# A change to a kernel

A Trainium2 kernel in raw Bass. Each change is traced through the code before it is run; then its result is given, and at the end why.

## The inputs

From the reference program:

~~~python
D_MODEL = 2048
BATCH = 1
SEQ = 256
DEPTH = 1
HEAD_DIM = 128
ATTN_Q_HEADS = 8
ATTN_KV_HEADS = 2
ATTN_GROUP = ATTN_Q_HEADS // ATTN_KV_HEADS
WINDOW = 128
ATTN_BLOCK = 128
ROPE_THETA = 10000.0
RET_HEADS = 8
RET_QK_DIM = 128
RET_V_DIM = 256
RET_CHUNK = 128
PEER_HEADS = 8
PEER_N_KEYS = 128
PEER_N_EXPERTS = PEER_N_KEYS * PEER_N_KEYS
PEER_TOPK = 16
PEER_KEY_DIM = 256
PEER_HALF_DIM = PEER_KEY_DIM // 2
PEER_TOKEN_BLOCK = 128
NORM_EPS = 1e-6
ATTN_Q_W = ATTN_Q_HEADS * HEAD_DIM
ATTN_KV_W = ATTN_KV_HEADS * HEAD_DIM
RET_QK_W = RET_HEADS * RET_QK_DIM
RET_V_W = RET_HEADS * RET_V_DIM
IN_WIDTHS = (ATTN_Q_W, ATTN_KV_W, ATTN_KV_W, RET_QK_W, RET_QK_W, RET_V_W, RET_V_W, D_MODEL, D_MODEL)
IN_WIDTH = ATTN_Q_W + 2 * ATTN_KV_W + 2 * RET_QK_W + 2 * RET_V_W + 2 * D_MODEL
D_MIX = D_MODEL
ATT_HEADS = (D_MIX // 2) // HEAD_DIM
D_ATT = ATT_HEADS * HEAD_DIM
D_RNN = D_MIX - D_ATT
RNN_BLOCKS = 8
RNN_BLOCK = D_RNN // RNN_BLOCKS
CONV_WIDTH = 4
LRU_C = 8.0
def setup_inputs(seed=0):
    out = dict(first_inputs(seed))
    for name, value in second_inputs(seed + 1).items():
        if name != "x":
            out[name + "_2"] = value
    return out
def setup_inputs(seed=0):
    import zlib
    import numpy as np
    out = dict(_drawn_inputs(seed))
    spreads = {}
    factors = {'attn_sinks': 3.276,
     'mix_norm_2': 3.021,
     'b_forget_2': 3.424,
     'q_norm_2': 8.0,
     'k_norm_2': 4.865,
     'b_rec_gate_2': 21.521,
     'b_in_gate_2': 8.0,
     'ple_norm_2': 64.0,
     'ffn_norm_2': 6.499}
    for name, (base, spread) in spreads.items():
        noise = np.random.default_rng([zlib.crc32(name.encode()), seed]).standard_normal(out[name].shape)
        drawn = base * np.exp(spread * noise) if base else spread * noise
        out[name] = __import__('jax').numpy.asarray(drawn.astype(out[name].dtype))
    for name, factor in factors.items():
        out[name] = (out[name] * factor).astype(out[name].dtype)
    return out
~~~

## The kernel

This version passes the check below. Parts that the changes do not touch are left out, as marked.

~~~python
import concourse.bass as bass
from concourse import mybir
from contextlib import ExitStack
P = 128
D = 2048
T2 = 2
KC = D // P
CH = 512
SLOTS = 4
UNIT = 4096
HEADS = 8
HD = 128
EXPERTS = 32
DE = 256
CAP = 64
# ... lines 16 to 24 left out
GATE_A, GATE_R = P1W, P1W + D
Q2, K2, V2, RN2, P2W = 0, 1024, 2048, 3072, 4096
W2_F, W2_RX, W2_RG = 3072, 3080, 4104
DOWN_ROWS = 3
def order_of_units():
    order = [("in", u) for u in range(30)]
    gates = [[("gate", 0, n, which, half) for which in range(2) for half in range(2)] for n in range(4)]
# ... lines 32 to 42 stand in the diff
    return order + [("ple", j) for j in range(8)]
IN1 = [(QA, 1024), (KA, 512), (QR, 1024), (KR, 1024), (VR, 1024), (VR + 1024, 1024), (GR, 1024), (GR + 1024, 1024)]
SETS = 15
# ... lines 46 to 64 stand in the diff
        spare = [3] if 12 <= n < P else [4] if n >= P else []
        ring = [0, 1, 2] + spare
        b = min(ring, key=lambda b: seen.get(b, (-1, 0))[0])
        earlier, count = seen.get(b, (None, 0))
        rows.append((b, earlier, count + 1))
        seen[b] = (n, count + 1)
    return rows
UP_ROWS = rows_of_up()
# ... lines 73 to 84 left out
CHUNK_E = [("rx", 0), ("rx", 1), ("q", 0), ("q", 1), ("k", 0), ("k", 1), ("rg", 0), ("rg", 1),
           ("v", 0), ("v", 1)]
def steps_of_first_block():
    after = {3: [("rope", 0)], 4: [("x1",)], 5: [("rope", 1)], 6: [("tr", QA, QA, 1024)], 7: [("tr", KA, KA, 256)],
             9: [("S", 0), ("S", 1)], 11: [("T", 0), ("T", 1)], 12: [("V", 0), ("V", 1)], 13: [("rope", 2)],
             14: [("rope", 3)], 16: [("tr", QR, QR, 1024)], 18: [("tr", KR, KR, 1024)], 20: [("gains",)]}
# ... lines 91 to 93 left out
def steps_beside_picks():
    pe, act, dve = {}, {}, {}
# ... lines 96 to 107 stand in the diff
        put(pe, x + 3, "keys", 0, c)
        put(act, x + 4, "keys", 0, c)
# ... lines 110 to 118 stand in the diff
    put(dve, x + 2, "rope1", 0)
    put(pe, x + 3, "turn_in1", 0, QA, 6)
# ... lines 121 to 163 left out
        put(act, y + j // 2 * 2 + 1, "turn_ret", j)
    at = y + 4
# ... lines 166 to 175 stand in the diff
            elif name == "att":
                put(dve, x + 1, "weigh", c)
            elif name == "ret":
# ... lines 179 to 188 left out
            else:
                y = x + 2 * (c // 2)
                put(act, y + 1, "query", 1, c)
# ... lines 192 to 195 left out
        if name == "mix":
            put(dve, x + 4, "sum1", 1)
            put(act, x + 5, "root1", 1)
# ... lines 199 to 205 stand in the diff
        put(act, start - 2, "root2", t)
        if t == 1:
# ... lines 208 to 210 left out
            put(pe, start - 3, "route", 0, range(KC))
# ... lines 212 to 216 left out
        put(dve, start - 1, "rstd2", t)
        for i, key in enumerate([key for key in ORDER if key[:2] == ("in2", t)]):
# ... lines 219 to 227 stand in the diff
        put(dve, start + 1 + 3 * hop, "soft2", t)
        for c in range(6):
            put(act, x[c] + hop, "in2", t, c)
        for j in range(2):
            put(pe, x[j] + hop + 1, "turn_rx", t, j)
            put(act, x[j] + 2 * hop + 1, "turn_rx", t, j)
        y = x[1] + 3 * hop + 1
        put(dve, y, "conv", t)
        y += 2
        for g in range(2):
            put(pe, y + g * (1 + hop), "gates2", t, g)
            put(act, y + g * (1 + hop) + hop, "gates2", t, g)
        y += 1 + hop
        put(pe, y + hop + 1, "sums", t)
        put(act, y + 2 * hop + 1, "sums", t)
        put(dve, y + 2 * hop + 1, "sums", t)
        z = y + 2 * hop if t == 0 else start + 10
        put(act, z, "lru1", t)
        put(dve, z + hop, "lru1", t)
        put(act, z + 2 * hop, "lru2", t)
        put(dve, z + 3 * hop, "lru2", t)
        for w in range(2):
            y = x[3 + 2 * w]
            put(dve, y + 2 * hop, "qk1", t, w)
            put(act, y + 3 * hop, "qk", t, w)
            put(dve, y + 4 * hop, "qk2", t, w)
            put(pe, y + 4 * hop + 1, "turn_qk", t, w)
            put(act, y + 5 * hop + 1, "turn_qk", t, w)
        y += 5 * hop + 2
        for c in (6, 7):
            put(act, x[c] + hop, "in2", t, c)
        for j in range(2):
            r = max(y, x[6 + j] + hop + 1)
            put(pe, r, "turn_rg", t, j)
            put(dve, r + hop, "turn_rg", t, j)
        for c in (8, 9):
            put(act, max(x[c] + hop, r + 2 * hop), "in2", t, c)
# ... lines 265 to 277 left out
        else:
            a = max(y, r - 1, x[9] - 2)
            for g in range(2):
# ... lines 281 to 286 left out
                put(act, a + g + 1, "T", n)
# ... lines 288 to 294 stand in the diff
                put(pe, y + 1, "turn3", 1, c)
                put(dve, y, "turn3", 1, c)
                put(pe, y + 2, "route", 1, range(4 * c, 4 * c + 4))
        put(dve, y + 3 * hop, "sum3", t)
        put(act, y + 4 * hop, "root3", t)
        put(dve, y + 5 * hop, "rstd3", t)
    ticks = max(pe) + 1
    return pe, act, dve, fifth, ticks
def two_blocks(nc, A, consts, out):
# ... lines 304 to 309 left out
    with ctx:
# ... lines 311 to 314 left out
        H = sb("H", [P, T2, D])
        XT = sb("XT", [P, T2, D])
        XS = sb("XS", [P, T2, D])
        W = sb("W", [P, SLOTS, UNIT])
# ... lines 319 to 322 left out
        WR = sb("WR", [P, KC, 36])
        WF = sb("WF", [P, KC, 8])
# ... lines 325 to 327 left out
        GP = sb("GP", [P, KC])
# ... lines 329 to 341 left out
        P1 = big[:, 0:2 * P1W].rearrange("p (t n) -> p t n", t=2)
        KDEC = big[:, 15360:16384].rearrange("p (h d) -> p h d", h=8)
        IN = big[:, 18432:18688].rearrange("p (b c) -> p b c", b=2)
        STATE = P1[:, 1, GR:GR + D].rearrange("p (h e) -> p h e", h=8)
# ... lines 346 to 364 left out
        P2 = big[:, 0:12288].rearrange("p (t n) -> p t n", t=2)[:, :, 0:P2W]
# ... lines 366 to 383 left out
        XTE = XS[:, :, :].rearrange("p b (k s) -> p b k s", k=KC)
# ... lines 385 to 442 left out
        bank = [ctx.enter_context(nc.psum_tensor(f"bank{i}", [P, CH], f32)) for i in range(8)]
        w_loaded = [sem(f"w_loaded{s}") for s in range(SLOTS)]
        w_used = sem("w_used")
# ... lines 446 to 466 left out
        mixed, turned1, kept1, sums_ready, root_ready, inverted = (
            sem(n) for n in ("mixed", "turned1", "kept1", "sums_ready", "root_ready", "inverted"))
# ... lines 469 to 502 left out
        gu_loaded = [sem(f"gu_loaded{s}") for s in range(SLOTS)]
# ... lines 504 to 506 left out
        ple_loaded, up_done, out_ready, out_stored = (
# ... lines 508 to 514 stand in the diff
            return D if key[1] == 1 and key[0] in WIDE else 1024 if key[0] in ("in2", "out2") and key[1] == 0 else CH
# ... lines 516 to 522 stand in the diff
            return W[:, half_slot(half, e), :].rearrange("p (g n) -> p g n", g=2)
        def packed(k):
# ... lines 525 to 527 left out
        def down_row(n):
            b = n % DOWN_ROWS
            return W[:, 2 + b // 2, (b % 2) * D:(b % 2 + 1) * D]
        def up_row(n):
            b = UP_ROWS[n][0]
            return (W[:, 3, D:2 * D], XS[:, 0, :], XS[:, 1, :], XT[:, 0, :], XT[:, 1, :])[b]
# ... lines 534 to 549 left out
        def query_out(t, c):
            return bank[4 + (c if t else c % 2)]
# ... lines 552 to 565 left out
        def att(n):
            if n < 2:
                return P1, QA, KA, VA, SM1[:, n, :, :], PT1[:, n:n + 1, :]
            return (P1, QA, KA, VA, SMQ, PTQ) if n < 4 else (P2, Q2, K2, V2, SM, PT)
        @block.sync
        def _(sp):
            w_in, w_ab, w_rb, w_out = A["w_in"][0], A["w_attn_branch"][0], A["w_ret_branch"][0], A["w_out"][0]
            w_q, w2, w_out2, w_pg = A["w_peer_query"][0], A["w_in_2"][0], A["w_out_2"][0], A["w_ple_gate_2"][0]
            col = {"q": Q2, "k": K2, "v": V2, "rx": W2_RX, "rg": W2_RG}
            def rows(w, half, c):
                return w.rearrange("(k p) n -> p k n", p=P)[:, 8 * half:8 * half + 8, ds(c, CH)]
            wide_from = {"gate_a": w_in[:, GATE_A:GATE_A + D], "gate_r": w_in[:, GATE_R:GATE_R + D], "att": w_ab,
                         "ret": w_rb, "mix": w_out, "query": w_q}
# ... lines 579 to 595 stand in the diff
                    return rows(w_in, key[4], (GATE_R if key[3] else GATE_A) + CH * key[2])
                if kind == "att":
                    return rows(w_ab, 0, CH * key[2])
                if kind == "ret":
# ... lines 600 to 607 stand in the diff
                if kind == "out2":
                    return rows(w_out2, key[3], CH * key[2])
                return rows(w_pg, key[1] % 2, CH * (key[1] // 2))
            def load(i):
                if EARLIER[i] is not None:
                    sp.wait_ge(w_used, EARLIER[i] + 1)
                sp.dma_start(slot(i, columns(ORDER[i])), source(ORDER[i])).then_inc(w_loaded[SLOT[i]], 16)
# ... lines 615 to 629 left out
            for i in range(9, INDEX["mix", 0, 0, 0]):
                load(i)
            sp.wait_ge(ret_kept, HEADS)
# ... lines 633 to 648 stand in the diff
            sp.wait_ge(added_dve, len(BY_DVE))
            for i in range(INDEX["in2", 1, 1, 0], UG):
# ... lines 651 to 655 left out
            def load_half(half, e, expert):
                to = half_of(half, e)
                loaded = gu_loaded[half_slot(half, e)]
                run = slice(half * D, (half + 1) * D)
# ... lines 660 to 663 left out
            for half in range(2):
                for e in range(2):
                    sp.wait_ge(w_used, UG - 3 + 2 * half + e)
# ... lines 667 to 693 left out
            for j in range(8):
                if j < SLOTS:
                    sp.wait_ge(gu_loaded[SLOT[UG + j]], n_rounds * (32 * PAIRS) + 32)
# ... lines 697 to 703 left out
        def _(pool):
            pool.wait_ge(w_used, 2)
# ... lines 706 to 718 left out
            pool.wait_ge(w_used, 8)
# ... lines 720 to 724 left out
            pool.wait_ge(w_used, INDEX["query", 0, 1, 0])
            pool.wait_ge(merged, 4)
            pool.wait_ge(keys_turned, 2)
            for n in range(PICKS):
# ... lines 729 to 735 left out
                b, earlier, _ = UP_ROWS[n]
                if earlier in BY_DVE:
                    pool.wait_ge(added_dve, DVE_COUNT[earlier] + 1)
# ... lines 739 to 745 stand in the diff
            n_rounds = pool.value_load(rounds[0:1, 0:1], min_val=1, max_val=MAX_ROUNDS)
            with pool.Fori(0, n_rounds) as r:
# ... lines 748 to 765 left out
        def _(pe):
            turns = 0
            def xt(k, t):
                return XT[:, t, k * P:(k + 1) * P]
            def turn_raw():
                for k in range(KC):
# ... lines 772 to 778 left out
            def unit_in(u):
# ... lines 780 to 782 left out
                pe.wait_ge(w_loaded[SLOT[u]], LANDED[u])
                for k in range(8):
                    if q == 0 and k % 4 == 0:
                        pe.wait_ge(xt_act if k else xt_dve, half + 1)
                    mm = pe.matmul(bank[q % 4][:, :], xt(8 * half + k, 0), slot(u)[:, k, :],
                                   start=half == 0 and k == 0, stop=half == 1 and k == 7)
                mm.then_inc(w_used, 1)
# ... lines 790 to 797 stand in the diff
                    last = pe.transpose(out[:, b * P:(b + 1) * P], src[:, b * P:(b + 1) * P], ident)
                return last
            def gate_unit(n, which, half):
# ... lines 801 to 805 left out
                unit(("gate", 0, n, which, half), gate_out(gi)[:, :], lambda k: xt(8 * half + k, 0), half == 0, half == 1)
            def att_unit(n):
# ... lines 808 to 813 left out
                unit(("att", 0, n), bank[branch_bank(n)][:, :], lambda k: P1[:, 0, QA + k * P:QA + (k + 1) * P], True, True)
            def ret_unit(n, half):
                unit(("ret", 0, n, half), bank[branch_bank(n) + 1][:, :],
# ... lines 817 to 820 left out
            def bank_free(name, c):
# ... lines 822 to 826 left out
                elif name in ("gate_r", "att"):
                    pe.wait_ge(gate_kept, 8 + 4 * (name == "att") + c + 1)
                elif name == "ret":
                    pe.wait_ge(weighed, c + 1)
                elif name == "mix":
                    pe.wait_ge(merged_kept, 4 + c + 1)
# ... lines 833 to 853 stand in the diff
                if half == 0 and c < 2:
# ... lines 855 to 859 left out
                unit(("mix", 0, c, half), mix_out(0, c)[:, :],
                     lambda k: P1[:, 0, GR + (8 * half + k) * P:GR + (8 * half + k + 1) * P], half == 0, half == 1)
            def turn1(t, c):
                pe.wait_ge(mixed, 4 * t + c + 1)
                if t == 0 and c >= 2:
                    pe.wait_ge(kept1, c - 1)
                elif t == 0:
# ... lines 867 to 881 stand in the diff
                    pe.wait_ge(qt_kept, c)
                elif t == 0:
                    pe.wait_ge(kept1, 4)
# ... lines 885 to 895 left out
            def route(t, ks):
                for k in ks:
                    mm = pe.matmul(bank[4 if t == 0 else 6][:, 0:36], xt(k, t), WR[:, k, :], start=k == 0, stop=k == KC - 1)
                if ks[-1] == KC - 1:
                    mm.then_inc(routed, 1)
            def turn(src, n):
# ... lines 902 to 907 left out
                for c in range(0, n, CH):
# ... lines 909 to 913 left out
                    last.then_inc(turned, 1)
# ... lines 915 to 921 stand in the diff
                    if j == 0 and g == 0:
# ... lines 923 to 925 left out
                    for k in range(ks):
                        mm = pe.matmul(bank[4 + c][:, :], xt(ks * j + k, 1), slot(i, width)[:, k, c * CH:(c + 1) * CH],
                                       start=j == 0 and k == 0, stop=ks * j + k == KC - 1)
                mm.then_inc(w_used, 1)
# ... lines 930 to 977 left out
            def scores(n):
                nonlocal scored_so_far
                buf, cq, ck, _, _, _ = att(n)
# ... lines 981 to 1011 left out
            def turn_probs(n):
                _, _, _, _, sm, _ = att(n)
# ... lines 1014 to 1021 left out
            def values(n):
                buf, _, _, cv, _, pt = att(n)
# ... lines 1024 to 1120 left out
            turn(GR, D)
# ... lines 1122 to 1138 left out
            for c in range(1, 4):
                mix_unit(c, 0)
                turn1(0, c - 1)
# ... lines 1142 to 1149 stand in the diff
                pe.wait_ge(x2_ready, t + 1)
                if t == 1:
                    pe.wait_ge(out2_added, 4)
                    pe.wait_ge(attn_kept, 6)
                turn_four(bank[c], H[:, t, c * CH:(c + 1) * CH]).then_inc(turned2, 1)
            def paired_unit(key, lhs, first, last):
# ... lines 1156 to 1173 stand in the diff
                        pe.wait_ge(out2_added, 2)
# ... lines 1175 to 1183 stand in the diff
                elif c >= 2 and half == 0:
                    pe.wait_ge(in2_kept, 10 + c - 1)
                unit(("in2", 1, c, half), bank[c % 2][:, :], lambda k: xt(8 * half + k, 1), half == 0, half == 1)
            def out2_unit(c, half):
# ... lines 1188 to 1195 left out
                at = RN2 if half else Q2
                unit(("out2", 1, c, half), out2_out(1, c)[:, :], lambda k: P2[:, 1, at + k * P:at + (k + 1) * P],
                     half == 1, half == 0)
            def forget_gate(t):
                pe.wait_ge(kept2, 4 * t + 4)
                for k in range(KC):
                    mm = pe.matmul(bank[2][:, 0:8], xt(k, t), WF[:, k, :], start=k == 0, stop=k == KC - 1)
                mm.then_inc(fl_done, 1)
            def turn_rx(t, j):
# ... lines 1205 to 1207 left out
                at = RN2 + j * CH
                turn_four(bank[3 - j], P2[:, t, at:at + CH]).then_inc(rx_turned, 1)
# ... lines 1210 to 1228 left out
            def turn_qk(t, w):
# ... lines 1230 to 1232 left out
                for j in range(2):
# ... lines 1234 to 1236 left out
                    turn_four(bank[2 + j], P2[:, t, at:at + CH]).then_inc(qk_turned, 1)
            def turn_rg(t, j):
                pe.wait_ge(in2_kept, 10 * t + 7 + j)
                pe.wait_ge(qk_kept, 4 * t + 3 + j)
                at = RN2 + j * CH
                turn_four(bank[2 + j], P2[:, t, at:at + CH]).then_inc(rg_turned, 1)
# ... lines 1243 to 1252 left out
            for n in range(TICKS):
# ... lines 1254 to 1256 left out
                if n in BY_PE:
                    m = PE_COUNT[n]
                    b, _, count = UP_ROWS[n]
                    pe.wait_ge(up_in[b], 16 * count)
# ... lines 1261 to 1265 left out
                for kind, *what in BESIDE_PE.get(n, ()):
                    if kind in WIDE and what[0] == 1:
# ... lines 1268 to 1282 left out
                    elif kind == "query":
                        query_unit(*what[1:])
# ... lines 1285 to 1292 left out
                    elif kind == "out2":
# ... lines 1294 to 1314 left out
                    elif kind == "route":
                        t, ks = what
                        pe.wait_ge(kept3, 4 * t + ks[-1] // 4 + 1)
                        if t == 1 and ks[0] == 0:
                            pe.wait_ge(probs_kept, 8)
                        route(t, ks)
# ... lines 1321 to 1333 left out
            for k in range(KC):
# ... lines 1335 to 1350 left out
            with pe.Fori(0, n_rounds) as r:
                with pe.Fori(0, PAIRS // 2) as i:
                    for p in range(2):
# ... lines 1354 to 1356 left out
                        for half in range(2):
                            for e in range(2):
                                pe.wait_ge(gu_loaded[half_slot(half, e)], r * (32 * PAIRS) + i * 64 + 32 * (p + 1))
                            for k in range(8):
                                for e in range(2):
                                    lo, hi = e * CAP, (e + 1) * CAP
                                    mm = pe.matmul(bank[2][lo:hi, :], XTE[:, p, 8 * half + k, lo:hi], moving(half, e, k),
# ... lines 1364 to 1378 left out
                        for n in range(4):
                            for f in range(2):
                                for e in range(2):
                                    lo, hi = e * CAP, (e + 1) * CAP
                                    mm = pe.matmul(bank[4 + n][lo:hi, :], HIDT[:, p, f, lo:hi], WD[:, e, f, n * CH:(n + 1) * CH],
# ... lines 1384 to 1397 left out
            for n in range(4):
# ... lines 1399 to 1407 left out
                for j in range(2):
                    u = UG + 2 * n + j
                    pe.wait_ge(w_loaded[SLOT[u]], LANDED[u])
                    for t in range(T2):
                        for k in range(8):
                            if n == 0 and t == 0:
                                pe.wait_ge(xt_dve if k % 2 else xt_act, 4 + (8 * j + k) // 2 + 1)
                            mm = pe.matmul(bank[2 * (n % 2) + t][:, :], xt(8 * j + k, t), slot(u)[:, k, :],
                                           start=j == 0 and k == 0, stop=j == 1 and k == 7)
                    mm.then_inc(w_used, 1)
        @block.scalar
        def _(act):
            def root_mean_square(ready, value, done):
# ... lines 1421 to 1424 left out
                act.activation(rms, ss, ACT.Sqrt, scale=1.0 / D, bias=eps).then_inc(done, 1)
            def keep_norm(which):
                for k in range(0, KC, 2):
# ... lines 1428 to 1437 left out
            def first_root(t):
                act.activation(XS[:, 1, :], H[:, t, :], ACT.Square, accum_out=ss[:, t:t + 1])
                act.drain()
                act.activation(rms[:, t:t + 1], ss[:, t:t + 1], ACT.Sqrt, scale=1.0 / D, bias=eps).then_inc(rms_ready, 1)
# ... lines 1442 to 1445 left out
            def root(ready, value, t, done):
                act.wait_ge(ready, value)
                act.activation(rms[:, t:t + 1], ss[:, t:t + 1], ACT.Sqrt, scale=1.0 / D, bias=eps).then_inc(done, 1)
            def square_tile(ready, t, done):
                act.wait_ge(ready, t + 1)
                act.drain()
                act.activation(P2[:, t, 0:D], H[:, t, :], ACT.Square, accum_out=ss[:, t:t + 1])
                act.drain()
                act.activation(rms[:, t:t + 1], ss[:, t:t + 1], ACT.Sqrt, scale=1.0 / D, bias=eps).then_inc(done, 1)
# ... lines 1455 to 1462 left out
            def keep_in1_turned(m, dst, b):
                act.wait_ge(turned, TURNS + m + 1)
                w = 256 if m == 2 else CH
# ... lines 1466 to 1472 stand in the diff
                    act.wait_ge(ret_out, HEADS + 4 * (g - 5))
                for c in range(width // CH):
# ... lines 1475 to 1481 left out
            def exps(n):
                _, _, _, _, sm, _ = att(n)
                _, _, nk = group(n)
# ... lines 1485 to 1492 left out
            def keep_probs(n):
                _, _, _, _, _, pt = att(n)
                _, _, nk = group(n)
# ... lines 1496 to 1508 left out
            def keep_scaled(t):
# ... lines 1510 to 1513 left out
                act.activation(XS[:, t, :].rearrange("p (k d) -> p k d", k=KC), H[:, t, :].rearrange("p (d k) -> p k d", k=KC),
                               ACT.Copy, scale=rstd[:, t:t + 1]).then_inc(xs_ready, 1)
            def keep_attended(n):
                buf, cq, _, _, _, _ = att(n)
                h0, t, _ = group(n)
# ... lines 1519 to 1526 left out
            for u in range(30):
                if u % 2:
                    c = u // 2
                    act.wait_ge(w_used, u + 1)
# ... lines 1531 to 1549 left out
            def keep_gate(n, which):
                act.wait_ge(w_used, INDEX["gate", 0, n, which, 1] + 1)
# ... lines 1552 to 1559 left out
            def keep_merged(t, n):
                act.wait_ge(merged_turned, 4 * t + n + 1)
                act.activation(P1[:, t, GR + n * CH:GR + (n + 1) * CH], bank[4 + n if t else branch_bank(n) + 1][:, :],
# ... lines 1563 to 1569 stand in the diff
                    act.wait_ge(query_turned, 4 * t + c - 1)
                act.activation(QN[:, c % 2, :], query_out(t, c)[:, :], ACT.Copy).then_inc(query_kept, 1)
# ... lines 1572 to 1581 left out
            def keep_keys(half):
                act.wait_ge(keys_turned, half + 1)
                if half == 0:
                    act.wait_ge(w_used, INDEX["ret", 0, 3, 1] + 1)
# ... lines 1586 to 1593 left out
            keep_turned(QR, D)
# ... lines 1595 to 1612 left out
            def gate_exps(g):
                act.wait_ge(best_ready, g + 1)
                gates = gate_all[:, g // 4, (g % 4) * BATCH:(g % 4 + 1) * BATCH]
# ... lines 1616 to 1622 stand in the diff
                if name == "v":
                    act.wait_ge(rnn_kept, 2 * t + 2)
                at = {"q": Q2, "k": K2, "v": V2, "rx": RN2, "rg": RN2}[name] + j * CH
                act.activation(P2[:, t, at:at + CH], bank[c % 2][:, :], ACT.Gelu_apprx_tanh if name == "rg" else ACT.Copy,
                               scale=rstd[:, t:t + 1]).then_inc(in2_kept, 1)
            gate_exps(0)
            for n in range(TICKS):
# ... lines 1630 to 1650 left out
                for kind, *what in BESIDE_ACT.get(n, ()):
# ... lines 1652 to 1671 left out
                    elif kind == "query":
# ... lines 1673 to 1720 left out
                    elif kind == "turn_qk":
                        t, w = what
                        for j in range(2):
                            at = w * 1024 + j * CH
                            act.wait_ge(qk_turned, 4 * t + 2 * w + j + 1)
                            act.activation(P2[:, t, at:at + CH], bank[2 + j][:, :], ACT.Copy).then_inc(qk_kept, 1)
# ... lines 1727 to 1746 left out
            for k in range(0, KC, 2):
# ... lines 1748 to 1766 left out
            for n in range(4):
                act.wait_ge(w_used, UG + 2 * n + 2)
# ... lines 1769 to 1774 left out
        def _(dve):
            TT, TS, STT = dve.tensor_tensor, dve.tensor_scalar, dve.scalar_tensor_tensor
            def scale_turned(which):
                for k in range(1, KC, 2):
# ... lines 1779 to 1793 left out
            def rope(t, at, heads):
# ... lines 1795 to 1797 left out
                spare = XSf[:, 0:1024] if t == 0 else P1[:, 1, VR + 1024:VR + D]
# ... lines 1799 to 1824 left out
            def prepare(n):
                _, _, _, _, sm, _ = att(n)
# ... lines 1827 to 1850 left out
            def normalize(n):
                _, _, _, _, sm, _ = att(n)
                _, _, nk = group(n)
# ... lines 1854 to 1883 left out
            def norm_ret():
# ... lines 1885 to 1894 left out
                TT(g, P1[:, 1, VR:VR + D], g, ALU.mult).then_inc(ret_ready, 1)
# ... lines 1896 to 1933 left out
            TT(P1[:, 0, GR:GR + D], P1[:, 0, VR:VR + D], P1[:, 0, GR:GR + D], ALU.mult).then_inc(ret_ready, 1)
            def merge(n):
                dve.wait_ge(w_used, INDEX["ret", 0, n, 1] + 1)
# ... lines 1937 to 1944 left out
            def weigh(c):
                dve.wait_ge(*wide_done("att", c))
# ... lines 1947 to 1949 left out
            def merge_wide(c):
                dve.wait_ge(*wide_done("ret", c))
# ... lines 1952 to 1956 left out
            def add_mix(t, c):
                if t == 0:
                    dve.wait_ge(w_used, INDEX["mix", 0, c, 1] + 1)
# ... lines 1960 to 1963 left out
            def keep1(t, c):
                dve.wait_ge(turned1, 4 * t + c + 1)
                scale_four(XT[:, t, c * CH:(c + 1) * CH], turn_out(t, c), 1, c).then_inc(kept1, 1)
# ... lines 1967 to 1982 left out
            def choose(g):
# ... lines 1984 to 1986 left out
                for half in range(2):
                    lo = 8 * half
# ... lines 1989 to 2008 left out
                for half in range(2):
                    lo = 8 * half
                    for h in range(2):
                        dve.max(BV[:, h, lo:lo + 8], CAND[:, h, :])
                    yield
                    dve.drain()
                    for h in range(2):
                        dve.max_index(PU[:, 0, h, lo:lo + 8], BV[:, h, lo:lo + 8], CAND[:, h, :])
# ... lines 2017 to 2030 left out
                places = iota[:, 0:16].unsqueeze(1).unsqueeze(1).to_broadcast([P, 2, 16, 16])
                hot = HOT
                for q in range(2):
                    TT(hot, PF[:, q, :, :].unsqueeze(3).to_broadcast([P, 2, 16, 16]), places, ALU.is_equal)
# ... lines 2035 to 2053 left out
            def add_weighed(n):
                b, _, count = UP_ROWS[n]
                h, j = H[:, n // P, :], n % TOPK
                dve.wait_ge(weight_ready, DVE_COUNT[n] + 1)
                dve.wait_ge(up_in[b], 16 * count)
# ... lines 2059 to 2157 left out
            def qk1(t, w):
                dve.wait_ge(in2_kept, 10 * t + 4 + 2 * w)
                x = P2[:, t, w * 1024:(w + 1) * 1024]
# ... lines 2161 to 2164 left out
            def qk2(t, w):
# ... lines 2166 to 2171 left out
                x = P2[:, t, w * 1024:(w + 1) * 1024].rearrange("p (h d) -> p h d", d=HD)
# ... lines 2173 to 2175 left out
            for _ in choose(0):
                pass
            coming = iter(())
            for n in range(TICKS):
# ... lines 2180 to 2195 left out
                for kind, *what in BESIDE_DVE.get(n, ()):
# ... lines 2197 to 2247 left out
                    elif kind == "turn_rg":
                        t, j = what
                        dve.wait_ge(rg_turned, 2 * t + j + 1)
                        TT(P2[:, t, RN2 + j * CH:RN2 + (j + 1) * CH].rearrange("p (b s) -> p b s", b=4),
# ... lines 2252 to 2254 left out
                        prepare(*what)
                    elif kind == "P":
# ... lines 2257 to 2263 stand in the diff
                        t, c = what
                        dve.wait_ge(turned3, 4 * t + c + 1)
# ... lines 2266 to 2365 left out
            for k in range(1, KC, 2):
# ... lines 2367 to 2450 left out
INPUTS = ["x", "attn_norm", "w_in", "attn_sinks", "w_attn_branch", "w_ret_branch", "w_out", "ffn_norm",
# ... lines 2452 to 2456 left out
def kernel(**inputs):
# ... lines 2458 to 2468 left out
    out = nc.dram_tensor("out", (1, 2 * P, D), mybir.dt.float32, kind="ExternalOutput").ap()
# ... lines 2470 to 2472 left out
~~~

## The check

Each version is built for the chip and then run in the instruction-level simulator with its race detector on. The run must end, and the outputs must be finite and agree with the reference within bounds. A version can fail by a data race, a semaphore race, a deadlock, NaN or inf, wrong values, a read of memory that it has not written, or a refusal by the build. The simulator fills memory that was never written with NaN and refuses most reads of bytes that still belong to an earlier tile. The race detector takes semaphore waits and drains, with what follows from them, as order. Queue order serves between TensorE's matmuls and transposes, except in the row-tile case below; on another engine it does not order a compute instruction's write after an earlier compute instruction's read, whatever the distance. It also counts as data races, when nothing orders them, two engines on one PSUM bank and 32-partition quadrant, reads included; two matmuls from different row tiles of one tiling mode into one bank and quadrant; and two Pool instructions in which different Q7 cores both read or both write the same 16 partitions, the cores being counted from each operand's start partition. A wait on an engine's compute instruction covers its earlier compute instructions. Most reads of SBUF or PSUM bytes last written under another tensor's name are refused, padding included.

## Change 1, to the kernel above

~~~diff
--- before.py
+++ after.py
@@ -32,11 +32,11 @@
     branch = [[("att", 0, n)] + [("ret", 0, n, half) for half in range(2)] for n in range(4)]
     order += gates[0] + gates[1] + branch[0] + gates[2] + branch[1] + gates[3] + branch[2] + branch[3]
     order += [("mix", 0, c, half) for c in range(4) for half in range(2)]
-    order += [("query", 0, c, half) for c in range(4) for half in range(2)]
-    order += [("in1", 1, g, j) for g in range(8) for j in range(2 if g == 1 else 4)]
+    order += [("query", 0, c, j) for c in range(4) for j in range(4 if c else 2)]
+    order += [("in1", 1, g, j) for g in range(8) for j in range(4 if g == 1 else 8)]
     for name in WIDE:
-        order += [(name, 1, j) for j in range(4 if name == "att" else 8)]
-    order += [("in2", 0, g, j) for g in range(5) for j in range(4)]
+        order += [(name, 1, j) for j in range(8 if name == "att" else 16)]
+    order += [("in2", 0, g, j) for g in range(5) for j in range(8)]
     order += OUT2[0]
     order += [("in2", 1, c, half) for c in range(10) for half in range(2)]
     order += OUT2[1]
@@ -46,19 +46,26 @@
 IN1_SETS = [SETS + sum(width // CH for _, width in IN1[:g]) for g in range(9)]
 TURNS = 11
 WIDE = ("gate_a", "gate_r", "att", "ret", "mix", "query")
-OUT2 = [[("out2", 0, g, j) for g in range(2) for j in (2, 3, 0, 1)],
+OUT2 = [[("out2", 0, g, j) for g in range(2) for j in (4, 5, 6, 7, 0, 1, 2, 3)],
         [("out2", 1, c, half) for half in (1, 0) for c in range(4)]]
 ORDER = order_of_units()
 INDEX = {key: i for i, key in enumerate(ORDER)}
-TWO_SLOTS, FOUR_AGAIN = INDEX["query", 0, 1, 0], INDEX["in2", 1, 0, 0]
+HALVES, WHOLE_AGAIN = INDEX["query", 0, 1, 0], INDEX["in2", 1, 0, 0]
 UG = INDEX["ple", 0]
-SLOT, LANDED, EARLIER = [], [], []
-for _i in range(len(ORDER)):
-    _slot = _i % SLOTS if _i < TWO_SLOTS else (_i - TWO_SLOTS) % 2 if _i < FOUR_AGAIN else (_i - FOUR_AGAIN) % SLOTS
-    _before = [j for j in range(_i) if SLOT[j] == _slot]
-    EARLIER.append(_before[-1] if _before else None)
-    SLOT.append(_slot)
-    LANDED.append(16 * (len(_before) + 1))
+def places_of_units():
+    places, landed, earlier, signals = [], [], [], [0] * SLOTS
+    for i in range(len(ORDER)):
+        half = HALVES <= i < WHOLE_AGAIN
+        s = (i - HALVES if half else i - WHOLE_AGAIN if i >= WHOLE_AGAIN else i) % SLOTS
+        lo, hi = (2048 * s, 2048 * (s + 1)) if half else (UNIT * s, UNIT * (s + 1))
+        there = [j for j in range(i) if places[j][1] < hi and lo < places[j][2]]
+        signals[s] += 16
+        places.append((s, lo, hi))
+        landed.append(signals[s])
+        earlier.append(there[-1] if there else None)
+    return places, landed, earlier
+PLACES, LANDED, EARLIER = places_of_units()
+SLOT = [place[0] for place in PLACES]
 def rows_of_up():
     rows, seen = [], {}
     for n in range(PICKS):
@@ -96,12 +103,12 @@
     def put(table, tick, *step):
         table.setdefault(tick, []).append(step)
     when = {}
-    for i in range(4):
-        key = ("query", 0, 2 + i // 2, i % 2)
-        when[key] = int(i * 2.3)
+    for i in range(8):
+        key = ("query", 0, 2 + i // 4, i % 4)
+        when[key] = int(i * 1.15)
         put(pe, when[key], *key)
     for c in (2, 3):
-        x = when["query", 0, c, 1]
+        x = when["query", 0, c, 3]
         put(act, x + 1, "query", 0, c)
         put(pe, x + 2, "turn_query", 0, c)
         put(act, x + 3, "turn_query", 0, c)
@@ -110,9 +117,9 @@
     at = x + 4
     last = []
     for i, key in enumerate([key for key in ORDER if key[:2] == ("in1", 1)]):
-        when[key] = at + i if i < 6 else int(at + 6 + (i - 6) * 1.25)
+        when[key] = at + i // 2 if i < 12 else int(at + 6 + (i - 12) * 0.625)
         put(pe, when[key], *key)
-        if i + 1 in (4, 6, 10, 14, 18, 22, 26, 30):
+        if i + 1 in (8, 12, 20, 28, 36, 44, 52, 60):
             last.append(when[key])
     x = last[0]
     put(act, x + 1, "in1", 0)
@@ -166,10 +173,10 @@
     for name in WIDE:
         units = [key for key in ORDER if key[:2] == (name, 1)]
         for i, key in enumerate(units):
-            when[key] = int(at + i * 1.1)
+            when[key] = int(at + i * 0.55)
             put(pe, when[key], *key)
         x = when[units[-1]]
-        at = max(at + len(units) * 1.1, x + 2)
+        at = max(at + len(units) * 0.55, x + 2)
         for c in range(4):
             if name in ("gate_a", "gate_r"):
                 put(act, x + 1, "gate", 1, WIDE.index(name), c)
@@ -199,7 +206,7 @@
             put(dve, x + 6, "rstd1", 1)
     fifth = x + 5
     for t in range(T2):
-        start, pace, hop = (134, 4, 1) if t == 0 else (261, 1, 0)
+        start, pace, hop = (134, 2, 1) if t == 0 else (261, 1, 0)
         put(dve, start - 5, "sum", t)
         put(act, start - 4, "final", t)
         put(dve, start - 3, "final", t)
@@ -219,9 +226,9 @@
             when[key] = start + i * pace
             put(pe, start + i * pace, *key)
         for i, key in enumerate(OUT2[t]):
-            when[key] = start + (20 + i) * pace
+            when[key] = start + ((20 if t else 40) + i) * pace
             put(pe, when[key], *key)
-        x = {c: when["in2", 1, c, 1] if t else when["in2", 0, c // 2, 3] for c in range(10)}
+        x = {c: when["in2", 1, c, 1] if t else when["in2", 0, c // 2, 7] for c in range(10)}
         put(pe, start + 1, "forget", t)
         put(dve, start + 1 + hop, "soft1", t)
         put(act, start + 1 + 2 * hop, "soft", t)
@@ -288,7 +295,7 @@
                 put(pe, a + g + 2, "V", n)
                 put(act, a + g + 2, "V", n)
         for c in range(4):
-            y = when["out2", 1, c, 0] if t else when["out2", 0, c // 2, 1]
+            y = when["out2", 1, c, 0] if t else when["out2", 0, c // 2, 3]
             put(dve, y + hop, "out2", t, c)
             put(act, y + 2 * hop, "squares3", t, c)
             if t == 1:
@@ -508,7 +515,11 @@
             sem(n) for n in ("ple_loaded", "up_done", "out_ready", "out_stored"))
         block = ctx.enter_context(nc.Block())
         def slot(i, n=CH):
-            return W[:, SLOT[i], :].rearrange("p (k n) -> p k n", n=n)
+            _, lo, hi = PLACES[i]
+            return W[:, :, :].rearrange("p s n -> p (s n)")[:, lo:hi].rearrange("p (k n) -> p k n", n=n)
+        def depth(key):
+            _, lo, hi = PLACES[INDEX[key]]
+            return (hi - lo) // columns(key)
         def columns(key):
             if key[0] == "in1":
                 return IN1[key[2]][1]
@@ -516,7 +527,7 @@
         def wide_done(name, c):
             if c < 3:
                 return wide_chunk, 3 * WIDE.index(name) + c + 1
-            return w_used, INDEX[name, 1, 3 if name == "att" else 7] + 1
+            return w_used, INDEX[name, 1, 7 if name == "att" else 15] + 1
         def half_slot(half, e):
             return 2 * half + e
         def half_of(half, e):
@@ -579,17 +590,20 @@
             def source(key):
                 kind, t = key[0:2]
                 if kind == "in1":
-                    at, width = IN1[key[2]]
-                    ks = 4096 // width
-                    return w_in.rearrange("(k p) n -> p k n", p=P)[:, ks * key[3]:ks * key[3] + ks, at:at + width]
-                if t == 1 and kind in WIDE:
-                    return wide_from[kind].rearrange("(k p) n -> p k n", p=P)[:, 2 * key[2]:2 * key[2] + 2, :]
-                if t == 0 and kind == "in2":
-                    at = col[CHUNK_E[2 * key[2]][0]]
-                    return w2.rearrange("(k p) n -> p k n", p=P)[:, 4 * key[3]:4 * key[3] + 4, at:at + 1024]
-                if t == 0 and kind == "out2":
-                    at = 1024 * key[2]
-                    return w_out2.rearrange("(k p) n -> p k n", p=P)[:, 4 * key[3]:4 * key[3] + 4, at:at + 1024]
+                    w, at = w_in, IN1[key[2]][0]
+                elif t == 1 and kind in WIDE:
+                    w, at = wide_from[kind], 0
+                elif kind == "query":
+                    w, at = w_q, CH * key[2]
+                elif t == 0 and kind == "in2":
+                    w, at = w2, col[CHUNK_E[2 * key[2]][0]]
+                elif t == 0 and kind == "out2":
+                    w, at = w_out2, 1024 * key[2]
+                else:
+                    w, at = None, 0
+                if w is not None:
+                    n, ks = columns(key), depth(key)
+                    return w.rearrange("(k p) n -> p k n", p=P)[:, ks * key[-1]:ks * key[-1] + ks, at:at + n]
                 if kind == "in":
                     return rows(w_in, key[1] % 2, CH * (key[1] // 2))
                 if kind == "gate":
@@ -600,8 +614,6 @@
                     return rows(w_rb, key[3], CH * key[2])
                 if kind == "mix":
                     return rows(w_out, key[3], CH * key[2])
-                if kind == "query":
-                    return rows(w_q, key[3], CH * key[2])
                 if kind == "in2":
                     name, n = CHUNK_E[key[2]]
                     return rows(w2, key[3], col[name] + CH * n)
@@ -633,16 +645,16 @@
             sp.dma_start(HN[0], A["ffn_norm"].to_broadcast([P, D])).then_inc(grow_loaded, 16)
             for i in range(INDEX["mix", 0, 0, 0], INDEX["query", 1, 0]):
                 load(i)
-            sp.wait_ge(w_used, INDEX["ret", 1, 7] + 1)
+            sp.wait_ge(w_used, INDEX["ret", 1, 15] + 1)
             sp.dma_start(HN[1], A["ffn_norm"].to_broadcast([P, D])).then_inc(grow_loaded, 16)
-            for i in range(INDEX["query", 1, 0], INDEX["in2", 0, 0, 2]):
+            for i in range(INDEX["query", 1, 0], INDEX["in2", 0, 0, 4]):
                 load(i)
             sp.wait_ge(peer_scored, 8)
             sp.dma_start(WREC, A["w_rec_gate_2"][0].rearrange("b i j -> i b j")).then_inc(lru_loaded, 16)
             sp.dma_start(WING, A["w_in_gate_2"][0].rearrange("b i j -> i b j")).then_inc(lru_loaded, 16)
             sp.wait_ge(dotted, P)
             sp.dma_start(GROW, A["final_norm"].unsqueeze(0).to_broadcast([P, D])).then_inc(grow_loaded, 16)
-            for i in range(INDEX["in2", 0, 0, 2], INDEX["in2", 1, 1, 0]):
+            for i in range(INDEX["in2", 0, 0, 4], INDEX["in2", 1, 1, 0]):
                 load(i)
             sp.wait_ge(dotted, PICKS)
             sp.wait_ge(added, len(BY_PE))
@@ -739,7 +751,7 @@
                 elif earlier is not None:
                     pool.wait_ge(added, PE_COUNT[earlier] + 1)
                 elif b >= 3:
-                    pool.wait_ge(w_used, INDEX[("query", 1, 7) if b == 4 else ("query", 0, 3, 1)] + 1)
+                    pool.wait_ge(w_used, INDEX[("query", 1, 15) if b == 4 else ("query", 0, 3, 3)] + 1)
                 pool.sem_inc(gathers, 1)
                 pool.indirect_dma_start(up_row(n), None, up_t, row).then_inc(up_in[b], 16)
             pool.wait_ge(rounds_ready, 1)
@@ -790,8 +802,9 @@
             def unit(key, out, lhs, first, last):
                 i = INDEX[key]
                 pe.wait_ge(w_loaded[SLOT[i]], LANDED[i])
-                for k in range(8):
-                    mm = pe.matmul(out, lhs(k), slot(i)[:, k, :], start=first and k == 0, stop=last and k == 7)
+                ks = depth(key)
+                for k in range(ks):
+                    mm = pe.matmul(out, lhs(k), slot(i)[:, k, :], start=first and k == 0, stop=last and k == ks - 1)
                 mm.then_inc(w_used, 1)
             def turn_four(out, src):
                 for b in range(4):
@@ -833,21 +846,19 @@
                 else:
                     pe.wait_ge(kept1, 4 + c + 1)
             def wide_unit(name, j):
-                i, count = INDEX[name, 1, j], 4 if name == "att" else 8
+                i, count = INDEX[name, 1, j], 8 if name == "att" else 16
                 first, last = j == 0, j == count - 1
                 at = {"att": QA, "ret": QR, "mix": GR}.get(name)
                 pe.wait_ge(w_loaded[SLOT[i]], LANDED[i])
                 if first and name in ("mix", "query"):
                     for c in range(3):
                         bank_free(name, c)
-                w = slot(i, D)
-                for c, k in [(c, k) for c in range(4) for k in range(2)] if first or last else [(c, k) for k in range(2) for c in range(4)]:
-                    if first and k == 0:
+                lhs = xt(j, 1) if at is None else P1[:, 1, at + j * P:at + (j + 1) * P]
+                for c in range(4):
+                    if first:
                         bank_free(name, c)
-                    b = 2 * j + k
-                    lhs = xt(b, 1) if at is None else P1[:, 1, at + b * P:at + (b + 1) * P]
-                    mm = pe.matmul(bank[4 + c][:, :], lhs, w[:, k, c * CH:(c + 1) * CH], start=first and k == 0, stop=last and k == 1)
-                    if last and k == 1 and c < 3:
+                    mm = pe.matmul(bank[4 + c][:, :], lhs, slot(i, D)[:, 0, c * CH:(c + 1) * CH], start=first, stop=last)
+                    if last and c < 3:
                         mm.then_inc(wide_chunk, 1)
                 mm.then_inc(w_used, 1)
             def mix_unit(c, half):
@@ -867,15 +878,16 @@
                     pe.wait_ge(merged, 4)
                     pe.wait_ge(merged_kept, 4)
                 turn_four(turn_out(t, c), H[:, t, c * CH:(c + 1) * CH]).then_inc(turned1, 1)
-            def query_unit(c, half):
-                if half == 0 and c >= 2:
+            def query_unit(c, j):
+                if j == 0 and c >= 2:
                     pe.wait_ge(query_kept, c - 1)
-                elif half == 0:
+                elif j == 0:
                     pe.wait_ge(mixed, 4)
                     pe.wait_ge(merged_kept, 4)
                 if c == 0:
-                    pe.wait_ge(kept1, 2 + 2 * half)
-                unit(("query", 0, c, half), query_out(0, c)[:, :], lambda k: xt(8 * half + k, 0), half == 0, half == 1)
+                    pe.wait_ge(kept1, 2 + 2 * j)
+                ks = 4 if c else 8
+                unit(("query", 0, c, j), query_out(0, c)[:, :], lambda k: xt(ks * j + k, 0), j == 0, ks * j + ks == KC)
             def turn_query(t, c):
                 pe.wait_ge(query_kept, 4 * t + c + 1)
                 if t == 0 and c:
@@ -915,7 +927,7 @@
                     turns += 1
             def in1_unit(g, j):
                 at, width = IN1[g]
-                ks = 4096 // width
+                ks = depth(("in1", 1, g, j))
                 i = INDEX["in1", 1, g, j]
                 pe.wait_ge(w_loaded[SLOT[i]], LANDED[i])
                 for c in range(width // CH):
@@ -1142,8 +1154,8 @@
                 mix_unit(c, 1)
             turn1(0, 3)
             for c in range(2):
-                query_unit(c, 0)
-                query_unit(c, 1)
+                for j in range(4 if c else 2):
+                    query_unit(c, j)
                 turn_query(0, c)
                 key_scores(0, c)
             def turn2(t, c):
@@ -1156,18 +1168,18 @@
                 i = INDEX[key]
                 pe.wait_ge(w_loaded[SLOT[i]], LANDED[i])
                 for c in range(2):
-                    for k in range(4):
+                    for k in range(2):
                         mm = pe.matmul(bank[c][:, :], lhs(k), slot(i, 1024)[:, k, c * CH:(c + 1) * CH],
-                                       start=first and k == 0, stop=last and k == 3)
+                                       start=first and k == 0, stop=last and k == 1)
                 mm.then_inc(w_used, 1)
             def in2_pair(g, j):
                 if g == 0:
                     pe.wait_ge(kept2, 4)
                 elif j == 0:
                     pe.wait_ge(in2_kept, 2 * g)
-                paired_unit(("in2", 0, g, j), lambda k: xt(4 * j + k, 0), j == 0, j == 3)
+                paired_unit(("in2", 0, g, j), lambda k: xt(2 * j + k, 0), j == 0, j == 7)
             def out2_pair(g, j):
-                if j == 2:
+                if j == 4:
                     if g == 0:
                         pe.wait_ge(in2_kept, 10)
                     else:
@@ -1175,9 +1187,8 @@
                     pe.wait_ge(rnn_kept, 2)
                 elif j == 0:
                     pe.wait_ge(attn_kept, 6)
-                at = RN2 if j >= 2 else Q2
-                paired_unit(("out2", 0, g, j), lambda k: P2[:, 0, at + (4 * (j % 2) + k) * P:at + (4 * (j % 2) + k + 1) * P],
-                            j == 2, j == 1)
+                at = (RN2 if j >= 4 else Q2) + 2 * (j % 4) * P
+                paired_unit(("out2", 0, g, j), lambda k: P2[:, 0, at + k * P:at + (k + 1) * P], j == 4, j == 3)
             def in2_unit(c, half):
                 if c == 0:
                     pe.wait_ge(kept2, 6 + 2 * half)
@@ -1466,7 +1477,7 @@
                 act.activation(P1[:, 1, dst:dst + w], bank[b][:, 0:w], ACT.Copy).then_inc(turn_kept, 1)
             def keep_in1(g):
                 at, width = IN1[g]
-                act.wait_ge(w_used, INDEX["in1", 1, g, 1 if g == 1 else 3] + 1)
+                act.wait_ge(w_used, INDEX["in1", 1, g, 3 if g == 1 else 7] + 1)
                 if g == 5:
                     act.wait_ge(roped, 8)
                 if g >= 6:
@@ -1563,7 +1574,7 @@
                                ACT.Copy).then_inc(merged_kept, 1)
             def keep_query(t, c):
                 if t == 0:
-                    act.wait_ge(w_used, INDEX["query", 0, c, 1] + 1)
+                    act.wait_ge(w_used, INDEX["query", 0, c, 3 if c else 1] + 1)
                 else:
                     act.wait_ge(*wide_done("query", c))
                 if 4 * t + c >= 2:
@@ -1616,7 +1627,7 @@
                 act.activation(gates, gates, ACT.Exp).then_inc(gate_exp, 1)
             def keep_in2(t, c):
                 name, j = CHUNK_E[c]
-                act.wait_ge(w_used, INDEX[("in2", 1, c, 1) if t else ("in2", 0, c // 2, 3)] + 1)
+                act.wait_ge(w_used, INDEX[("in2", 1, c, 1) if t else ("in2", 0, c // 2, 7)] + 1)
                 act.wait_ge(inverted, norm_count(2, t))
                 if name == "rg":
                     act.wait_ge(rx_turned, 2 * t + j + 1)
@@ -2257,7 +2268,7 @@
                         normalize(*what)
                     elif kind == "out2":
                         t, c = what
-                        dve.wait_ge(w_used, INDEX[("out2", 1, c, 0) if t else ("out2", 0, c // 2, 1)] + 1)
+                        dve.wait_ge(w_used, INDEX[("out2", 1, c, 0) if t else ("out2", 0, c // 2, 3)] + 1)
                         h = H[:, t, c * CH:(c + 1) * CH]
                         TT(h, out2_out(t, c)[:, :], h, ALU.add).then_inc(out2_added, 1)
                     elif kind == "turn3":
~~~

### Trace

1. Hunks in order, without judgement.
- `order_of_units`: query(0, c≥1), in1, the wide units, in2(0) and out2(0) are cut in half, so there are twice as many.
- Ring tables: `places_of_units` gives (s, lo, hi) in W, with LANDED per semaphore `s` and EARLIER per overlap.
- `steps_beside_picks`: ticks halved for query, in1, wide, in2 and out2.
- `slot`, `depth`, `wide_done`, `source`: views of W, and the DRAM slices.
- sp and pool: thresholds on `w_used` renamed to the new last indices.
- PE: `unit`, `wide_unit`, `query_unit`, `in1_unit`, `paired_unit`, `in2_pair`, `out2_pair` (for the halved units banks 0, 1, 4 to 7, and `w_used`).
- ACT and DVE: `w_used` indices in `keep_in1`, `keep_query`, `keep_in2` and the out2 add.

2. Index arithmetic. There are 30 "in" units, 16 gates, 12 branch units and 8 mix units, so ("query",0,0,0) is 66 and HALVES is 68. The half units number 12 + 60 + 88 + 40 + 16 = 216, so WHOLE_AGAIN is 284. Then 20 + 8 units give UG = 312. Since (312-284)%4 is 0, `SLOT[UG + j]` is still j for j < 4.

3. Space of the halves. Places are 2048*s to 2048*(s+1), s from 0 to 3, so elements 0 to 8191, which is W slots 0 and 1. `down_row` uses slots 2 and 3, and `up_row` 0 uses the upper half of slot 3. No overlap arises in the middle. Pool starts after `w_used` reaches 68, when units 0 to 67 have been read. That closes the picks against the whole units.

4. Shapes. A 1024-wide half unit has depth 2, and 8 units cover 16 blocks. in1 g=1 has width 512 and depth 4, so 4 units cover 16. Wide units have depth 1: 16 units, or 8 for "att" (1024 rows). Query c≥1 has depth 4 over 4 units. Query c=0 lies before HALVES, with depth 8 over 2 units, and `ks = 4 if c else 8` agrees. `source` slices `ks * key[-1]` in each case, and t=1 query is caught by the WIDE branch first. These agree.

5. Accumulation. In `out2_pair`, j runs 4..7 and then 0..3. j=4 reads RN2+0, j=7 reads RN2+6P, j=0 reads Q2 and j=3 reads Q2+6P; start is at j=4 and stop at j=3. `in2_pair` reads xt(2j+k), with j=7 giving 14 and 15. `wide_unit` at j=0 starts each of banks 4 to 7 once after `bank_free`, and at j=15 (j=7 for "att") stops them. `wide_chunk` still rises three times per name and `w_used` once per unit. The values are right.

6. Do the new ticks break a dependency? Query ticks are 0,1,2,3,4,5,6,8, so x is 3 for c=2 and 8 for c=3. `query_unit(3, 0)` at tick 4 waits for `query_kept >= 2`, which chunks 0 and 1 supply. in1 starts at tick 12: the 8th unit is at 15 as before, the 12th at 17 as before, the 20th at 22 against 21. in2 (t=0) chunk ends move by 2 ticks, while out2's first unit stays at start+80 and its j=0 unit at start+88. Where the t=0 attention groups sit is in left-out lines, so nothing is concluded for them.

7. sp order. Units up to INDEX["in2",0,0,4]-1 are loaded before `peer_scored`, and 284 and 285 before `dotted >= PICKS`. Units 286 and 287 return to W slots 2 and 3 only after `dotted` and both added counts. That closes the picks against the later whole units.

8. Does each load still wait for the unit that used its semaphore before? Within the halves, unit i and unit i-4 share place and semaphore, so `EARLIER[i] = i-4` covers both. At the return, 284 waits for 281 used (its semaphore's previous unit is 280), and 285 for 283 used (previous 281). 286 and 287 come later on the sp queue (previous 282, 283). That end is closed.

9. The entry to the halves is different. Units 64, 65, 66, 67 fill whole slots 0 to 3, on `w_loaded[0..3]`.
- 68: s=0, elements 0..2048, overlaps 64. EARLIER 64, same semaphore: fine.
- 69: s=1, elements 2048..4096, still inside whole slot 0. `there[-1]` is 64, yet its semaphore is `w_loaded[1]`, last given to unit 65.
- 70: s=2, elements 4096..6144, overlaps 65. EARLIER 65; semaphore last given to 66.
- 71: s=3, elements 6144..8192. EARLIER 65; semaphore last given to 67.

10. Can unit 69's increments meet the wait for unit 65? `load(69)` runs `sp.wait_ge(w_used, 65)`, which says only that unit 64's matmuls are finished. PE next runs `pe.wait_ge(w_loaded[SLOT[65]], LANDED[65])`. `w_loaded[1]` has had units 1, 5, ..., 61 (16 of them, 256), so LANDED[65] is 272 and LANDED[69] is 288. Unit 65's DMA was issued once 61 was used; nothing printed makes sp wait for it to land. If PE is stalled on it, sp may already have issued 69, and both DMAs add to one counter. Some engines' ones from 69 can bring the count to 272 while parts of 65 are missing.

11. Does queue order rescue this? Both DMAs come from sp. The Trainium skill's DMA page says completion is not FIFO per issuing engine, and that two DMAs in flight on one semaphore let a wait pass before the earlier has landed. The loop from mix(0,0,0) up to query(1,0), that is units 58 up to the wide query, is plain `load(i)` calls with no wait between 65 and 69. The later `w_used` waits are no help, since 69 is already out.

12. Same question for 70 and 71. `load(70)` needs `w_used >= 66`. PE then waits on `w_loaded[2]` for 66, which 70 can help to meet. 71 passes the same threshold and adds to `w_loaded[3]` beside 67. So three pairs are open. Before the change, 68 onward alternated over semaphores 0 and 1, each following the used unit of its own slot.

13. Weighing. Shapes, sums, bank waits and the return to whole slots hold. What fails is the split of semaphore from place at units 69, 70 and 71: EARLIER follows the overlap, while the semaphore's previous DMA may still be in flight. Stale weights are possible on hardware, but the first report expected is the semaphore race, because PE's wait for unit 65 can be met by different increments. A pass would need DMAs of one queue to be counted as ordered.

Verdict before the run: it fails with a semaphore race (chance of passing: 17 in 100).

### Result

The version failed with a semaphore race.

~~~text
SemaphoreRace: SP (I-197) increments semaphore 101:w_loaded1 from 272 to 288 and is not ordered after PE (I-4537)'s wait for it >= 272, which can be met by SP (I-189) (incremented it to 272) and also by this update: on hardware the wait may pass after either.
~~~

## Trying a fix

Step 9 found this: I-189 is unit 65's load, which brings `w_loaded1` to 272, I-197 is unit 69's, which brings it to 288, and I-4537 is PE's wait for unit 65. `there` must also count units on semaphore `s`, mending 70 and 71 too.

~~~diff
--- before.py
+++ after.py
@@ -59,5 +59,5 @@
         s = (i - HALVES if half else i - WHOLE_AGAIN if i >= WHOLE_AGAIN else i) % SLOTS
         lo, hi = (2048 * s, 2048 * (s + 1)) if half else (UNIT * s, UNIT * (s + 1))
-        there = [j for j in range(i) if places[j][1] < hi and lo < places[j][2]]
+        there = [j for j in range(i) if places[j][0] == s or places[j][1] < hi and lo < places[j][2]]
         signals[s] += 16
         places.append((s, lo, hi))
~~~

EARLIER becomes 65, 66 and 67 for units 69, 70 and 71, so each load follows the matmuls behind PE's wait on its semaphore. Unit 68 keeps 64; 284 and 285 keep 281 and 283; 286 and 287 get 282 and 283. All of these precede their loads' consumers on PE, so no cycle arises. Places and counts stay. The remaining risk is a fault in the shifted ticks, whose surrounding lines are partly left out. Chance of passing: 85 in 100.

The patched version passed the check.

The run confirms that no reported fault is left in the check; the patched version was not run on a chip. The patch cures the fault. It gives up some early issue: unit 69's load now waits for one more unit than before, unit 70's for one and unit 71's for two. Four separate semaphores for the half units, with their own counts, would be another place to mend, if that many are still free. The counts in the message name the units: on `w_loaded1`, 272 is LANDED[65] and 288 is LANDED[69].

## Why change 1 failed

For a wait for at least a count, an increment that it did not count is safe when it is ordered after the wait, or after the increments that the wait counted. Queue order alone gives two loads neither order, and `load(69)` waited only until unit 64 was used, which comes before PE's wait for unit 65. The Trainium skill's DMA page says that two DMAs in flight on one semaphore let a wait pass before the earlier has landed. On a chip PE could read stale weights of unit 65.

While place and semaphore were the same slot, one wait in `load` served both.

The trace in hindsight. The forecast of a semaphore race was right. Steps 9 and 10 decided it.

Step 6 is false on in1. "the 8th unit is at 15 as before, the 12th at 17 as before" and "at 22 against 21": the old last query unit was at int(3*2.3) = 6, so `at` was 10 and the corresponding old ticks were 13, 15 and 19. The new 15, 17 and 22 are right. Step 10's "PE next runs" is loose: after unit 64, PE first runs `turn1(0, 2)` and then waits for unit 65, which leaves the race as it is.

The first run reports one pair. The pairs 66/70 and 67/71 of step 12 are the same fault, unreported, and the patched version orders them too. Its pass agrees with the shapes and sums of steps 4 and 5 and, for the check, with the new ticks as a whole, including the attention groups that step 6 left open. No run tested a hunk alone.

To carry over. When buffers are re-cut so that a semaphore no longer belongs to one place, check each DMA at the transition twice: it must be ordered after the last user of the bytes, and its increments must be ordered after the earlier wait on their semaphore or after the increments that this wait counted.
